# A change to a kernel

A Trainium2 kernel in Tile. Each change is traced through the code before it is run; then its result is given, and at the end why.

## The inputs

From the reference program:

~~~python
D_MODEL = 1024
BATCH = 1
SEQ = 512
DEPTH = 2
GRID_W = 64
CTX_LEN = 256
HEAD_DIM = 128
N_HEADS = D_MODEL // HEAD_DIM
N_KV_HEADS = N_HEADS // 4
Q_GROUP = N_HEADS // N_KV_HEADS
Q_BLOCK = 128
ATTN_SCALE = HEAD_DIM ** -0.5
ROPE_THETA = 10000.0
ROPE_PAIRS = HEAD_DIM // 4
CONV_WIDTH = 31
CONV_CH = D_MODEL
POOL_WINDOWS = (2, 4, 8, 16)
POOL_GROUPS = len(POOL_WINDOWS)
POOL_CH = D_MODEL
POOL_GROUP_CH = POOL_CH // POOL_GROUPS
N_BRANCH = 3
D_FF = 2816
FFN_CONV_WIDTH = 3
N_MOD = 6
ATTN_W = N_HEADS * HEAD_DIM
KV_W = N_KV_HEADS * HEAD_DIM
Q_END = ATTN_W
K_END = Q_END + KV_W
V_END = K_END + KV_W
CONV_END = V_END + 2 * CONV_CH
POOL_END = CONV_END + POOL_CH
D_IN = POOL_END + N_BRANCH * D_MODEL
DEEPNORM_ALPHA = (2 * DEPTH) ** 0.25
DEEPNORM_BETA = (8 * DEPTH) ** -0.25
LN_EPS = 1e-5
RMS_EPS = 1e-6
N_MIXERS = 4
HEAD_DIM_2 = 64
ROPE_THETA_2 = 500000.0
ROT_DIM = HEAD_DIM_2 // 4
NEG_INF = -1e30
DIL_PAIRS = ((128, 1), (512, 4), (2048, 16))
BAND_BLOCK = 64
def setup_inputs(seed=0):
    out = dict(first_inputs(seed))
    for name, value in second_inputs(seed + 1).items():
        if name != "x":
            out[name + "_2"] = value
    return out
def setup_inputs(seed=0):
    import zlib
    import numpy as np
    out = dict(_drawn_inputs(seed))
    spreads = {}
    factors = {'ctx': 8.0,
     'c_ctx': 5.827,
     'b_ada': 4.867,
     'b_in': 8.0,
     'q_gain': 8.0,
     'k_gain': 8.0,
     'conv_dw_b': 8.0,
     'conv_ln_g': 8.0,
     'conv_ln_b': 8.0,
     'conv_pw_b': 8.0,
     'pool_scale': 6.956,
     'b_out': 7.724,
     'ffn_dw_b': 8.0,
     'a_norm_2': 8.0,
     'b_norm_2': 8.0,
     'b_q_norm_2': 8.0,
     'b_kv_norm_2': 8.0,
     'ple_norm_2': 8.0,
     'final_norm_2': 2.791}
    for name, (base, spread) in spreads.items():
        noise = np.random.default_rng([zlib.crc32(name.encode()), seed]).standard_normal(out[name].shape)
        drawn = base * np.exp(spread * noise) if base else spread * noise
        out[name] = jnp.asarray(drawn.astype(out[name].dtype))
    for name, factor in factors.items():
        out[name] = (out[name] * factor).astype(out[name].dtype)
    return out
~~~

## The kernel

This version passes the check below. Parts that the changes do not touch are left out, as marked.

~~~python
import math
from contextlib import ExitStack
import numpy as np
import concourse.bass as bass
import concourse.tile as tile
from concourse import mybir
from concourse.masks import make_identity
F32 = mybir.dt.float32
F32R = mybir.dt.float32r
BF16 = mybir.dt.bfloat16
ALU = mybir.AluOpType
AF = mybir.ActivationFunctionType
AX = mybir.AxisListType
P = 128
D = 1024
KD = D // P
DEPTH = 2
LAT = 512
CTX = 256
# ... lines 20 to 30 left out
class Feat:
    def __init__(self, net, T, nch, tag="s8"):
        self.net, self.T, self.nch, self.tag = net, T, nch, tag
        self.per = 1024 // T
        self.tiles = [None] * ((nch + self.per - 1) // self.per)
    def tile(self, i):
        if self.tiles[i] is None:
# ... lines 38 to 45 left out
class Unit:
    def __init__(self, w, nk, no, rows=P):
        self.w, self.nk, self.no, self.rows = w, nk, no, rows
    def part(self, hl, k, c0, c1):
        return self.w[: self.rows, hl, k * self.no + c0 : k * self.no + c1]
# ... lines 51 to 53 left out
class Net:
    BUFS = {"s8": 11, "s4": 6, "w": 6, "raw": 3, "t2": 4, "pad": 6, "st": 16, "row": 3, "fa": 2, "colst": 2, "br": 1}
    def __init__(self, ctx, tc, A, out):
        self.tc, self.nc, self.A, self.out = tc, tc.nc, A, out
        self.pool = ctx.enter_context(tc.tile_pool(name="sb", bufs=1))
        self.psum = ctx.enter_context(tc.tile_pool(name="ps", bufs=1, space=bass.MemoryType.PSUM))
# ... lines 60 to 71 left out
    def sb(self, shape, dt, tag, bufs=None):
# ... lines 73 to 77 left out
        return self.psum.tile([P, n], F32, tag=tag, name=f"{tag}_{self.n}", bufs={"b2": 2, "mm": 3, "acc": 1}[tag])
# ... lines 79 to 102 left out
    def unit(self, src, nk, no, rows=P):
        n = nk * no
        raw = self.sb([P, 1024], F32, "raw")
        self.nc.sync.dma_start(
            raw[:rows, :n].rearrange("p (k o) -> p k o", o=no), src.rearrange("(k p) o -> p k o", p=rows)
# ... lines 108 to 111 left out
        self.split(w[:rows, 0, :n], w[:rows, 1, :n], raw[:rows, :n], self.nc.gpsimd if on_pool else None)
        return Unit(w, nk, no, rows)
    def mm(self, out, l, r, first, last):
        mm = self.nc.tensor.matmul
        mm(out, lhsT=l[0], rhs=r[0], start=first, stop=False)
        mm(out, lhsT=l[0], rhs=r[1], start=False, stop=False)
        return mm(out, lhsT=l[1], rhs=r[0], start=False, stop=last)
    def bias_rows(self, rows, mul=1.0):
        nc = self.nc
        n = 32 * len(rows)
        k = 1 if mul == 1.0 else 2
        b = self.sb([96, 512], F32R, "br")
        raw = self.sb([96, 512], F32, "t2")
        hi = self.sb([96, 512], F32R, "t2")
        for q, row in enumerate(rows):
# ... lines 127 to 129 left out
        nc.vector.scalar_tensor_tensor(out=b[:n], in0=hi[:n].bitcast(F32), scalar=self.parts[:n, 0:1], in1=raw[:n],
                                       op0=ALU.mult, op1=ALU.add)
        return [b[32 * q : 32 * q + 32, :] for q in range(len(rows))]
    def add_row(self, out, b, q, n):
        r = slice(32 * q, 32 * q + 32)
        self.nc.tensor.matmul(out, lhsT=self.ones[r], rhs=b[:, :n], start=False, stop=True)
    def fm_gemm(self, X, W, cols, cb, lead=0):
# ... lines 137 to 143 left out
        if lead:
            held = []
            for starts in cols[:lead]:
                us = [self.unit(W[: nk * P, c0 : c0 + P], nk, P) for c0 in starts]
                pss = [self.ps("mm")[:, : X.T] for _ in starts]
                products(us, pss, 0, H)
                held.append((us, pss))
            for g, (us, pss) in enumerate(held):
# ... lines 152 to 154 left out
        for g, starts in enumerate(cols):
            if g < lead:
                continue
            us = [self.unit(W[: nk * P, c0 : c0 + P], nk, P) for c0 in starts]
            pss = []
            for u in us:
                ps = self.ps("mm")[:, : X.T]
                products([u], [ps], 0, X.T)
                pss.append(ps)
            cb(g, *pss)
            yield
    def tm_units(self, W, c0, n, k0, nk):
# ... lines 167 to 170 left out
        if tail < P:
            r0 = (k0 + nk - 1) * P
            last = self.unit(W[r0 : r0 + tail, c0 : c0 + n], 1, n, tail)
            return self.tm_units(W[:r0], c0, n, k0, nk - 1) + [(last, 0)]
        while k < nk:
            m = min(per, nk - k)
            u = self.unit(W[(k0 + k) * P : (k0 + k + m) * P, c0 : c0 + n], m, n)
# ... lines 178 to 180 left out
    def tm_gemm(self, X, W, c0, n, cb, br=None, k0=0, nk=None, kw0=None, toks=None, steps=False,
                slack=1):
        nk = X.nch if nk is None else nk
        us = self.tm_units(W, c0, n, k0 if kw0 is None else kw0, nk)
        toks = toks or [lambda a, t=t: a[:, t * P : t * P + P] for t in range(X.T // P)]
        late = []
        for t, tk in enumerate(toks):
            ps = self.ps("mm")[:, :n]
            for k in range(nk):
                u, i = us[k]
                l = (tk(X.hi(k0 + k)[: u.rows]), tk(X.lo(k0 + k)[: u.rows]))
                r = [u.part(hl, i, 0, n) for hl in (0, 1)]
                self.mm(ps, l, r, k == 0, k == nk - 1 and br is None)
            if br is not None:
# ... lines 195 to 197 left out
            late.append(cb(t, ps))
            if steps:
                yield
        for i, f in enumerate(late):
# ... lines 202 to 205 left out
    def call(self, f):
        if f is not None:
            f()
    def fill(self, n):
        for _ in range(n):
            if self.filler is not None and next(self.filler, "end") == "end":
                self.filler = None
    def bcast(self, dst, row):
        self.nc.sync.dma_start(dst, row.partition_broadcast(P))
    def transpose_in(self, src, X, t):
        nc = self.nc
        for c0 in range(0, X.nch, 8):
            ps = self.ps("b2").rearrange("p (c q) -> p c q", q=P)
            n = min(8, X.nch - c0)
            for c in range(n):
                nc.tensor.transpose(ps[:, c, :], src[:, (c0 + c) * P : (c0 + c + 1) * P], self.ident)
            for i in range(0, n, X.per):
                m = min(X.per, n - i)
                T = X.tile((c0 + i) // X.per)
                tk = slice(t * P, t * P + P)
                self.split(T[:, 0, :m, tk], T[:, 1, :m, tk], ps[:, i : i + m, :])
    def rsqrt(self, out, src, scale, eps):
        n = src.shape[-1]
        nc = self.nc
        nc.gpsimd.tensor_scalar(out, src, scalar1=scale, scalar2=eps, op0=ALU.mult, op1=ALU.add)
        nc.gpsimd.tensor_tensor(out=out, in0=out, in1=self.nhalf[:, :n], op=ALU.pow)
    def ln_stats(self, halves):
        nc = self.nc
        st = self.st()
        for i, h in enumerate(halves):
            nc.vector.bn_stats(out=st[:, 6 * i : 6 * i + 6], in_=h)
        mv = self.st()
        nc.vector.bn_aggr(out=mv[:, 0:2], in_=st[:, 0:12].rearrange("p (a b) -> p a b", b=6))
        self.rsqrt(mv[:, 2:3], mv[:, 1:2], 1.0, LN_EPS)
        return mv
    def load_cols(self, l):
        nc, A = self.nc, self.A
        cols = self.sb([P, 424], F32, "cols")
        off = {}
        groups = [
            [("b_in", A["b_in"][l, 1536:7680], 48), ("dwb", A["conv_dw_b"][l], 8), ("lng", A["conv_ln_g"][l], 8),
             ("lnb", A["conv_ln_b"][l], 8), ("pwb", A["conv_pw_b"][l], 8), ("psc", A["pool_scale"][l], 8)],
            [("dww", A["conv_dw_w"][l, 0:16], 128)],
            [("dww2", A["conv_dw_w"][l, 16:31], 120)],
            [("fww", A["ffn_dw_w"][l], 66), ("fwb", A["ffn_dw_b"][l], 22)],
        ]
        c = 0
        for g in groups:
            tot = sum(n for _, _, n in g)
            stg = self.sb([P, P], F32, "colst")
            r = 0
            for name, ap, n in g:
                if len(ap.shape) == 2:
                    src = ap.rearrange("k (c p) -> (k c) p", p=P)
                else:
                    src = ap.rearrange("(c p) -> c p", p=P)
                nc.sync.dma_start(stg[r : r + n, :], src)
                off[name] = c + r
                r += n
            ps = self.ps("mm")
            nc.tensor.transpose(ps[:, :tot], stg[:tot, :], self.ident[:tot, :tot])
            nc.vector.tensor_copy(cols[:, c : c + tot], ps[:, :tot])
            c += tot
        half = self.sb([P, 48], F32, "half")
        nc.vector.tensor_scalar_mul(half[:, :32], cols[:, off["b_in"] + 8 : off["b_in"] + 40], 0.5)
        b = off["b_in"]
        nc.vector.tensor_scalar_mul(half[:, 0:8], cols[:, b + 8 : b + 16], 0.5)
        nc.vector.tensor_scalar_mul(half[:, 8:32], cols[:, b + 24 : b + 48], 0.5)
        nc.vector.tensor_scalar_mul(half[:, 32:48], cols[:, off["lng"] : off["lng"] + 16], 0.5)
        nc.vector.tensor_scalar_mul(cols[:, off["dww"] : off["dww"] + 248], cols[:, off["dww"] : off["dww"] + 248], 0.5)
        nc.vector.tensor_scalar_mul(cols[:, off["pwb"] : off["pwb"] + 8], cols[:, off["pwb"] : off["pwb"] + 8], 2.0)
        self.cl, self.off, self.half = cols, off, half
    def col(self, name, i):
        o = self.off[name] + i
        return self.cl[:, o : o + 1]
    def hcol(self, i):
        return self.half[:, i : i + 1]
    def ada_cond(self):
        nc, A = self.nc, self.A
        rows = self.sb([16, P], F32, "colst")
        nc.sync.dma_start(rows[0:8, :], A["c"][0].rearrange("(c p) -> c p", p=P))
        nc.sync.dma_start(rows[8:16, :], A["c_ctx"].rearrange("(c p) -> c p", p=P))
        ps = self.ps("mm")
        nc.tensor.transpose(ps[:, :16], rows, self.ident[:16, :16])
        s = self.sb([P, 16], F32, "cond")
        th = self.sb([P, 16], F32, "cond2")
        nc.vector.tensor_copy(s, ps[:, :16])
        nc.scalar.activation(th, s, AF.Tanh, scale=0.5)
        nc.vector.tensor_scalar_mul(s, s, 0.5)
        nc.vector.scalar_tensor_tensor(out=s, in0=th, scalar=1.0, in1=s, op0=ALU.add, op1=ALU.mult)
        self.cond = s
        self.cw = self.sb([P, KD, 4], F32R, "cw")
        for i in range(2):
            self.split(self.cw[:, :, 2 * i], self.cw[:, :, 2 * i + 1], s[:, 8 * i : 8 * i + 8])
        sel = self.A["k_sel"]
        self.sel = self.sb([32, 2], F32, "sel")
        nc.sync.dma_start(self.sel, sel)
    def ada_first(self):
# ... lines 304 to 317 stand in the diff
                for k in range(0, KD, 2):
                    raw = self.sb([P, 1024], F32, "raw" if k % 4 else "s4")
                    src = A["w_ada"][0][k * P : (k + 2) * P, D * i + 512 * n : D * i + 512 * n + 512]
                    nc.sync.dma_start(raw.rearrange("p (k o) -> p k o", o=512), src.rearrange("(k p) o -> p k o", p=P))
# ... lines 322 to 336 stand in the diff
        nc.vector.tensor_scalar(o, src, scalar1=0.5 if kind == 2 else 1.0, scalar2=1.0 if kind == 1 else 0.0,
                                op0=ALU.mult, op1=ALU.add)
    def ada(self, l, n0, n1):
        nc, A = self.nc, self.A
        if l not in self.mods:
            self.mods[l] = self.dram([2, 6, D])
        mod = self.mods[l]
        for n in range(n0, n1):
            us = self.tm_units(A["w_ada"][l], n * 512, 512, 0, KD)
            ps = self.ps("mm")
            for k in range(KD):
                u, i = us[k]
                for hl in range(2):
                    nc.tensor.matmul(ps[:4, :], lhsT=self.cw[:, k, :], rhs=u.part(hl, i, 0, 512),
                                     start=(k == 0 and hl == 0), stop=(k == KD - 1 and hl == 1))
            r = self.sb([32, 512], F32, "t2")
            nc.gpsimd.memset(r, 0.0)
            nc.sync.dma_start(r[4:5, :], A["b_ada"][l, n * 512 : n * 512 + 512].unsqueeze(0))
            nc.scalar.copy(r[0:4, :], ps[:4, :])
            ps2 = self.ps("mm")
            nc.tensor.matmul(ps2[:2, :], lhsT=self.sel, rhs=r, start=True, stop=True)
            o = self.sb([2, 512], F32, "t2")
            self.ada_out(l, n, o, ps2[:2, :], 2)
            nc.sync.dma_start(mod[:, n // 2, (n % 2) * 512 : (n % 2) * 512 + 512], o)
            yield
    def ada_vec(self, l, n0, n1):
        nc, A = self.nc, self.A
        if l not in self.mods:
            self.mods[l] = self.dram([2, 6, D])
        mod = self.mods[l]
        def finish(n, acc):
            for s, v in enumerate(acc):
                b = self.sb([1, 512], F32, "t2")
                nc.sync.dma_start(b, A["b_ada"][l, n * 512 : n * 512 + 512].unsqueeze(0))
                ps = self.ps("acc")
                nc.tensor.matmul(ps[:1, :], lhsT=self.ones128[:, 0:1], rhs=v, start=True, stop=True)
                nc.vector.tensor_add(b, b, ps[:1, :])
                self.ada_out(l, n, b, b, 1)
                nc.sync.dma_start(mod[s, n // 2, (n % 2) * 512 : (n % 2) * 512 + 512].unsqueeze(0), b)
        late = None
        for n in range(n0, n1):
            at = self.sb([P, 2, 512], F32, "s4")
            acc = [at[:, s, :] for s in range(2 if n < 4 else 1)]
            for k in range(0, KD, 2):
                raw = self.sb([P, 1024], F32, "raw")
                src = A["w_ada"][l][k * P : (k + 2) * P, n * 512 : n * 512 + 512]
                nc.sync.dma_start(raw.rearrange("p (k o) -> p k o", o=512), src.rearrange("(k p) o -> p k o", p=P))
                for i in range(2):
                    w = raw[:, i * 512 : i * 512 + 512]
                    for s, v in enumerate(acc):
                        c = self.cond[:, 8 * s + k + i : 8 * s + k + i + 1]
                        if k + i == 0:
                            nc.vector.tensor_scalar_mul(v, w, c)
                        else:
                            nc.vector.scalar_tensor_tensor(out=v, in0=w, scalar=c, in1=v, op0=ALU.mult, op1=ALU.add)
                if k == KD // 2 and late is not None:
                    finish(*late)
                yield
            late = (n, acc)
        finish(*late)
        yield
    def mod_rows(self, l, s, i):
        m = self.mods[l]
# ... lines 400 to 406 stand in the diff
            sc, sh = self.mod_rows(l, S.s, 0)
# ... lines 408 to 419 stand in the diff
        t1 = self.sb([P, 2, D], F32, "s8")
        gb, bb = t1[:, 0, :], t1[:, 1, :]
        self.bcast(gb, g)
        self.bcast(bb, b)
        r = {"g": gb, "b": bb}
        if gate is not None:
            r["gate"] = self.sb([P, D], F32, "s4")
            self.bcast(r["gate"], gate)
        if mod is not None:
            t2 = self.sb([P, 2, D], F32, "s8")
            a, sh = t2[:, 0, :], t2[:, 1, :]
            self.bcast(a, mod[0])
            self.bcast(sh, mod[1])
            tmp = self.sb([P, D], F32, "s4")
            nc.gpsimd.tensor_mul(tmp, a, bb)
            nc.gpsimd.tensor_add(sh, tmp, sh)
            nc.gpsimd.tensor_mul(a, a, gb)
            r["A"], r["B"] = a, sh
        return r
    def ln_finish(self, S, y, t, st_in, bc, xout, h_out, done=None):
        nc = self.nc
        mv = self.st()
        nc.vector.bn_aggr(out=mv[:, 0:2], in_=st_in[:, 0:12].rearrange("p (a b) -> p a b", b=6))
        self.rsqrt(mv[:, 2:3], mv[:, 1:2], 1.0, LN_EPS)
        mu, rs = mv[:, 0:1], mv[:, 2:3]
        nc.vector.scalar_tensor_tensor(out=mv[:, 3:4], in0=mu, scalar=-1.0, in1=rs, op0=ALU.mult, op1=ALU.mult)
        if done is not None:
            nc.scalar.activation(y, y, AF.Identity, scale=rs, bias=mv[:, 3:4])
            nc.vector.tensor_mul(y, y, bc["g"])
            nc.gpsimd.tensor_add(y, y, bc["b"])
            return done(t, y)
        late = None
        if "A" in bc:
            h = self.sb([P, D], F32, "s4")
            nc.vector.scalar_tensor_tensor(out=h, in0=y, scalar=mu, in1=bc["A"], op0=ALU.subtract, op1=ALU.mult)
            nc.vector.scalar_tensor_tensor(out=h, in0=h, scalar=rs, in1=bc["B"], op0=ALU.mult, op1=ALU.add)
            late = h_out(t, h)
        def residual():
            nc.scalar.activation(y, y, AF.Identity, scale=rs, bias=mv[:, 3:4])
            nc.gpsimd.tensor_mul(y, y, bc["g"])
            nc.gpsimd.tensor_add(y, y, bc["b"])
            nc.sync.dma_start(xout[t * P : t * P + P, :], y)
        if xout is not None:
            self.deferred.append(residual)
        return late
    def flush(self):
        for f in self.deferred:
            f()
        self.deferred = []
    def head_norm(self, ps, nh, gain, rope_t):
        nc = self.nc
        n = nh * P
        junk = self.sb([P, P], F32, "junk")
        ss = self.st()
        for h in range(nh):
            nc.scalar.activation(junk, ps[:, h * P : h * P + P], AF.Square, accum_out=ss[:, h : h + 1])
        self.rsqrt(ss[:, 4 : 4 + nh], ss[:, 0:nh], 1.0 / P, RMS_EPS)
        q = self.sb([P, 2, 512], F32, "s4")
        q1, a = q[:, 0, :n], q[:, 1, :n]
        for h in range(nh):
            nc.vector.scalar_tensor_tensor(out=q1[:, h * P : h * P + P], in0=ps[:, h * P : h * P + P],
                                           scalar=ss[:, 4 + h : 5 + h], in1=gain, op0=ALU.mult, op1=ALU.mult)
        if rope_t is None:
            return q1
        def heads(v):
            return v.rearrange("p (h a f i) -> p h a f i", a=2, f=2, i=32)
        def table(i):
            v = self.rope[:, rope_t, i, :].rearrange("p (a i) -> p a i", a=2)
            return v.unsqueeze(1).to_broadcast([P, nh, 2, 32])
        b = self.sb([P, 512], F32, "t2")[:, :n]
        for f in range(2):
            nc.gpsimd.tensor_mul(heads(a)[:, :, :, f, :], heads(q1)[:, :, :, f, :], table(0))
            nc.vector.tensor_mul(heads(b)[:, :, :, f, :], heads(q1)[:, :, :, 1 - f, :], table(1))
# ... lines 493 to 497 left out
        ps = self.ps("acc")[:, : nh * P].rearrange("p (h q) -> p h q", q=P)
# ... lines 499 to 503 left out
    def gains(self, l):
        nc = self.nc
        self.set_bias(l)
        self.gain = self.sb([P, 2, P], F32, "gain")
        self.bcast(self.gain[:, 0, :], self.A["q_gain"][l])
        self.bcast(self.gain[:, 1, :], self.A["k_gain"][l])
# ... lines 510 to 528 left out
    def attend(self, nt, q, kT, vs, nkeys, o_dram, sums, gap):
# ... lines 530 to 540 left out
        def output(t, h0, Ps):
            acc = self.ps("acc")[:, :256]
            pts = []
            for k0 in range(0, nkc, 2):
                pts.append(turned(Ps, k0))
# ... lines 546 to 550 left out
                for i in ([len(pts) - 2] if nkc > 2 else []) + ([len(pts) - 1] if last else []):
                    pt = pts[i]
                    for j in range(2):
                        c = slice(j * 256, j * 256 + 256)
# ... lines 555 to 560 left out
        for t in range(nt):
            qt = q(t)
            for h0 in (0, 2):
                Ps = []
                for h in (h0, h0 + 1):
                    S = self.ps("b2")
# ... lines 567 to 573 left out
                    nc.scalar.activation(Pt[:, :nkeys], S[:, :nkeys], AF.Exp, bias=s[:, 0:1], accum_out=sums(t, h))
                    Ps.append(Pt)
                gap()
                if late is not None:
# ... lines 578 to 582 left out
    def inverse_rows(self, sums, nt):
        nc = self.nc
        T = nt * P
        ps = self.ps("mm")
# ... lines 587 to 590 left out
        rows = self.dram([8, T])
        nc.sync.dma_start(rows, r[:, :T])
        return rows
    def conv_gemm(self, l, S, X, convh, chains, chains2):
# ... lines 595 to 597 left out
        def chain2(j, pad):
            o = convh(j)
            nc.scalar.activation(o, pad[:, 0:T], AF.Identity, bias=self.col("dwb", j), scale=self.col("dww", j))
# ... lines 601 to 605 left out
        def chain(j, pad):
            o = convh(j)
            nc.scalar.activation(o, pad[:, 0:T], AF.Identity, bias=self.col("dwb", j), scale=self.col("dww", j))
            for k in range(1, 31):
                yield
                nc.vector.scalar_tensor_tensor(out=o, in0=pad[:, k : k + T], scalar=self.col("dww", 8 * k + j), in1=o,
                                               op0=ALU.mult, op1=ALU.add)
# ... lines 613 to 615 left out
        for j in range(8):
# ... lines 617 to 622 left out
            nc.scalar.activation(th, ps, AF.Tanh, bias=self.hcol(j), scale=0.5)
# ... lines 624 to 628 left out
            pad = self.sb([P, T + 30], F32, "pad")
# ... lines 630 to 632 left out
            nc.scalar.activation(u, ps, AF.Identity, bias=self.col("b_in", j))
            nc.vector.scalar_tensor_tensor(out=u, in0=th, scalar=1.0, in1=u, op0=ALU.add, op1=ALU.mult)
            if j in CONV2:
                chains2.append(chain2(j, pad))
            else:
                chains.append(chain(j, pad))
            yield
    def gate1(self, l, S, X, sig):
        nc = self.nc
        def cb(j, ps):
            o = sig(j)
            nc.scalar.activation(o, ps, AF.Tanh, bias=self.hcol(16 + j), scale=0.5)
            nc.gpsimd.tensor_scalar(o, o, scalar1=0.5, scalar2=0.5, op0=ALU.mult, op1=ALU.add)
        return self.fm_gemm(X, self.A["w_in"][l], [(5632 + P * i,) for i in range(8)], cb)
    def gate0(self, l, S, X, m, o_dram, rows):
        nc = self.nc
        def cb(j, ps):
            th = self.sb([P, 512], F32, "t2")[:, : S.T]
            nc.scalar.activation(th, ps, AF.Tanh, bias=self.hcol(8 + j), scale=0.5)
# ... lines 652 to 654 left out
            self.bcast(inv, rows()[j])
            nc.gpsimd.tensor_mul(o, o, inv)
            self.mark = nc.vector.scalar_tensor_tensor(out=m(j), in0=th, scalar=1.0, in1=o, op0=ALU.add, op1=ALU.mult)
        return self.fm_gemm(X, self.A["w_in"][l], [(4608 + P * i,) for i in range(8)], cb)
    def pool_branch(self, l, S, X, m, between):
        nc, A = self.nc, self.A
        T = S.T
        def pooled(g, pl):
            w = WINDOWS[g]
            def cb(i, ps):
                j = 2 * g + i
                rc = self.sb([P, 512], F32, "t2")[:, :T]
                self.bcast(rc, A["k_rcnt_" + S.name][g])
                pad = self.sb([P, T + 30], F32, "pad")
                nc.gpsimd.memset(pad[:, 0:15], 0.0)
                nc.gpsimd.memset(pad[:, T + 15 : T + 30], 0.0)
                nc.scalar.activation(pad[:, 15 : 15 + T], ps, AF.Identity, bias=self.col("b_in", 16 + j))
# ... lines 672 to 674 left out
                    nxt = self.sb([P, T + 30], F32, "pad")
# ... lines 676 to 690 left out
        def mixed(g, pl):
            pu = self.unit(A["pool_w"][l, g], 2, 256)
            def cb(i, ps):
                j = 2 * g + i
                th = self.sb([P, 512], F32, "t2")[:, :T]
                nc.scalar.activation(th, ps, AF.Tanh, bias=self.hcol(24 + j), scale=0.5)
# ... lines 697 to 701 left out
                nc.vector.scalar_tensor_tensor(out=v, in0=th, scalar=1.0, in1=mx, op0=ALU.add, op1=ALU.mult)
                self.mark = nc.vector.scalar_tensor_tensor(out=m(j), in0=v, scalar=self.col("psc", j), in1=m(j),
                                                           op0=ALU.mult, op1=ALU.add)
            yield from self.fm_gemm(X, A["w_in"][l], [(6656 + 256 * g,), (6784 + 256 * g,)], cb)
        pls = []
        for g in range(4):
            pls.append(Feat(self, T, 2))
# ... lines 709 to 718 left out
    def conv_ln(self, l, S, convh, C):
# ... lines 720 to 723 left out
            ps = self.ps("b2")
# ... lines 725 to 737 left out
        for j in range(KD):
# ... lines 739 to 742 left out
            nc.scalar.activation(th, h, AF.Tanh, bias=self.hcol(40 + j), scale=self.hcol(32 + j))
            nc.scalar.activation(h, h, AF.Identity, bias=self.col("lnb", j), scale=self.col("lng", j))
            nc.vector.scalar_tensor_tensor(out=h, in0=th, scalar=1.0, in1=h, op0=ALU.add, op1=ALU.mult)
            self.split(C.hi(j), C.lo(j), h)
            yield
    def pointwise(self, l, S, C, sig, m, M):
        nc = self.nc
        def cb(j, ps):
            v = self.sb([P, 512], F32, "t2")[:, : S.T]
            nc.vector.scalar_tensor_tensor(out=v, in0=ps, scalar=self.col("pwb", j), in1=sig(j), op0=ALU.add, op1=ALU.mult)
# ... lines 753 to 755 left out
    def chunked(self, T, tag="s8"):
        per = 2048 // T
        tiles = [None] * (KD // per)
        def get(c):
            i = c // per
            if tiles[i] is None:
# ... lines 762 to 766 left out
    def ytiles(self):
        ys = {}
        def get(t):
            if t // 2 not in ys:
                ys[t // 2] = self.sb([P, 2, D], F32, "s8")
            return ys[t // 2][:, t % 2, :]
        return get
    def out_ln(self, S, M, W, bias, bc, xin, xout, h_out):
# ... lines 775 to 777 left out
        for n in range(2):
            cs = slice(n * 512, n * 512 + 512)
            def cb(t, ps, n=n, cs=cs):
                xt = self.sb([P, 512], F32, "t2")
                nc.sync.dma_start(xt, xin[t * P : t * P + P, cs])
                yt = y(t)
                nc.vector.tensor_mul(yt[:, cs], ps, bc["gate"][:, cs])
                nc.vector.scalar_tensor_tensor(out=yt[:, cs], in0=xt, scalar=ALPHA, in1=yt[:, cs], op0=ALU.mult, op1=ALU.add)
                nc.vector.bn_stats(out=sts[t][:, 6 * n : 6 * n + 6], in_=yt[:, cs])
                return self.ln_finish(S, yt, t, sts[t], bc, xout, h_out) if n == 1 else None
            yield from self.tm_gemm(M, W, n * 512, 512, cb, br=(bias[n], n),
                                    slack=1 + n)
        self.flush()
    def ffn(self, l, S, X, bc, xin, xout, h_out, done=None, y=None, lead=False, before_last=None):
        nc, A = self.nc, self.A
# ... lines 793 to 795 left out
        def up(H, j0, j1):
            def cb(i, pa, pu):
                j = j0 + i
                pad = self.sb([P, T + 30], F32, "pad")
# ... lines 800 to 803 left out
                nc.vector.tensor_scalar(a, pad[:, 0:T], scalar1=self.col("fww", j), scalar2=self.col("fwb", j),
                                        op0=ALU.mult, op1=ALU.add)
                for k in (1, 2):
                    nc.vector.scalar_tensor_tensor(out=a, in0=pad[:, k : k + T], scalar=self.col("fww", 22 * k + j), in1=a,
                                                   op0=ALU.mult, op1=ALU.add)
                th = self.sb([P, 512], F32, "t2")[:, :T]
                nc.scalar.activation(th, a, AF.Tanh, scale=0.5)
                nc.vector.scalar_tensor_tensor(out=a, in0=th, scalar=1.0, in1=a, op0=ALU.add, op1=ALU.mult)
# ... lines 812 to 816 left out
        def down(H, gi, j0, j1):
            if gi == 1:
                gate.append(self.sb([P, D], F32, "s4"))
                self.bcast(gate[0], self.gate_row(l, S.s, 1))
            for n in range(2):
                cs = slice(n * 512, n * 512 + 512)
                def cb(t, ps, n=n, cs=cs):
# ... lines 824 to 827 left out
                    if gi == 1:
                        nc.vector.tensor_add(yt[:, cs], yt[:, cs], ps)
                        xt = self.sb([P, 512], F32, "t2")
                        nc.sync.dma_start(xt, xin[t * P : t * P + P, cs])
                        nc.gpsimd.tensor_mul(yt[:, cs], yt[:, cs], gate[0][:, cs])
                        nc.vector.scalar_tensor_tensor(out=yt[:, cs], in0=xt, scalar=ALPHA, in1=yt[:, cs], op0=ALU.mult, op1=ALU.add)
                        return None
                    b = bc()
# ... lines 836 to 841 left out
        for gi, (j0, j1) in enumerate(groups):
            H = Feat(self, T, j1 - j0)
            yield from up(H, j0, j1)
            if before_last is not None and gi == len(groups) - 1:
# ... lines 846 to 848 left out
    def rms_norm(self, xt, g):
        st = self.st()
        h = self.sb([P, D], F32, "s4")
        self.nc.scalar.activation(h, xt, AF.Square, accum_out=st[:, 0:1])
        self.rsqrt(st[:, 1:2], st[:, 0:1], 1.0 / D, RMS_EPS)
        self.nc.vector.scalar_tensor_tensor(out=h, in0=xt, scalar=st[:, 1:2], in1=g, op0=ALU.mult, op1=ALU.mult)
# ... lines 855 to 857 left out
    def add_out(self, X, W, x, done, k0=0, nk=None, kw0=None):
        nc = self.nc
        for n in range(2):
            cs = slice(n * 512, n * 512 + 512)
            def cb(t, ps, n=n, cs=cs):
                nc.vector.tensor_add(x(t)[:, cs], x(t)[:, cs], ps)
                if n == 1 and done is not None:
                    return done(t, x(t))
            yield from self.tm_gemm(X, W, n * 512, 512, cb, k0=k0, nk=nk, kw0=kw0,
                                    slack=2 if n and done is not None else 1)
    def mlp(self, i, x, X, done):
        nc, A = self.nc, self.A
# ... lines 870 to 879 left out
    def ple_proj(self, i):
        nc, A = self.nc, self.A
# ... lines 882 to 887 left out
        self.pj[i] = self.dram([LAT, D])
        for n in range(2):
            cs = slice(n * 512, n * 512 + 512)
# ... lines 891 to 895 left out
    def ple(self, i, x, X, done):
        nc, A = self.nc, self.A
        for n in range(2):
            cs = slice(n * 512, n * 512 + 512)
            def cb(t, ps, n=n, cs=cs):
# ... lines 901 to 904 left out
                nc.vector.scalar_tensor_tensor(out=th, in0=th, scalar=1.0, in1=pj, op0=ALU.add, op1=ALU.mult)
# ... lines 906 to 909 left out
    def rope_small(self, v, r, cos, sin):
# ... lines 911 to 914 left out
        def bc(a):
            return a.unsqueeze(1).to_broadcast([P, nh, a.shape[-1]])
        nc.vector.tensor_mul(t1, v[:, :, 0 : 2 * r], bc(cos))
        nc.vector.tensor_mul(t2[:, :, 0:r], v[:, :, r : 2 * r], bc(sin[:, 0:r]))
        nc.vector.tensor_mul(t2[:, :, r : 2 * r], v[:, :, 0:r], bc(sin[:, r : 2 * r]))
        nc.vector.tensor_add(v[:, :, 0 : 2 * r], t1, t2)
    def mixer_a(self, x, X, done):
        nc, A = self.nc, self.A
# ... lines 923 to 935 left out
        def project(g):
            tk = [toks(g, t) for t in range(4)]
            T = []
            for which in range(2):
# ... lines 940 to 952 left out
                T.append(dst)
# ... lines 954 to 957 left out
        def scores(g, t):
# ... lines 959 to 974 left out
            for h0 in range(0, 5, 2 * hpb):
                hs = list(range(h0, min(5, h0 + 2 * hpb)))
                S = self.ps("b2")
                at = {h: S[:, 512 * (h % 2) + nk * ((h - h0) // 2) :][:, :nk] for h in hs}
                for h in hs:
                    r = slice(64 * (h % 2), 64 * (h % 2) + 64)
# ... lines 981 to 988 left out
                for h in hs:
                    nc.scalar.activation(Pt[:, h, :nk], at[h], AF.Exp, bias=row[:, 320 + h : 321 + h],
                                         accum_out=row[:, 325 + h : 326 + h])
            return g, t, kts, L, row, Pt
        def values(g, t, kts, L, row, Pt):
# ... lines 994 to 997 left out
                tp = self.ps("b2")
# ... lines 999 to 1005 left out
            for h in range(5):
                for c, kt in enumerate(kts):
# ... lines 1008 to 1020 left out
            nc.vector.tensor_tensor(out=e, in0=mn.unsqueeze(1).to_broadcast([P, 3, 5]), in1=nm, op=ALU.subtract)
# ... lines 1022 to 1026 left out
            nc.vector.tensor_mul(e, e, mn.unsqueeze(1).to_broadcast([P, 3, 5]))
            h = self.sb([P, D], F32, "s4")
            nc.gpsimd.memset(h[:, 960:1024], 0.0)
            heads = lambda v: v.rearrange("p (h d) -> p h d", d=64)
            for i in range(2):
                nc.gpsimd.tensor_mul(heads(h[:, 320 * i + 320 : 320 * i + 640]), heads(L[:, i, 0:320]),
                                     e[:, i, :].unsqueeze(2).to_broadcast([P, 5, 64]))
            nc.vector.tensor_mul(heads(h[:, 0:320]), heads(o[:, :320]), e[:, 2, :].unsqueeze(2).to_broadcast([P, 5, 64]))
            return lambda: self.transpose_in(h, OT, t)
        def attention(g):
            late, prev = None, None
            for t in range(4):
                cur = scores(g, t)
                yield
                if prev is not None:
                    nxt = values(*prev)
                    if late is not None:
# ... lines 1044 to 1048 left out
            for f in (late, nxt):
                if f is not None:
# ... lines 1051 to 1058 left out
    def mixer_b(self, x, X, done):
        nc, A = self.nc, self.A
# ... lines 1061 to 1065 left out
        self.bcast(gb[:, 0:256], A["b_q_norm_2"][0])
        self.bcast(gb[:, 256:384], A["b_kv_norm_2"][0])
        CQ, CK = Feat(self, LAT, 2), Feat(self, LAT, 2)
        KT = [self.sb([P, 2, 2, 512], F32R, "s8") for _ in range(2)]
        def cb(t, ps):
# ... lines 1071 to 1081 left out
            self.rope_small(z[:, 448:480].unsqueeze(1), 16, rp[:, t, 0:32], rp[:, t, 32:64])
            nc.gpsimd.tensor_copy(z[:, 480:512], z[:, 448:480])
            def late():
                tk = slice(t * P, t * P + P)
# ... lines 1086 to 1093 left out
        r = slice(64, P)
# ... lines 1095 to 1103 left out
        def group(hg):
            raw = self.sb([P, 1024], F32, "raw")
# ... lines 1106 to 1118 left out
            for t in range(4):
                ps = self.ps("mm")[:, :256]
                tk = slice(t * P, t * P + P)
# ... lines 1122 to 1130 left out
            q = self.sb([P, 512], F32, "raw")
# ... lines 1132 to 1141 left out
        def scores(h, t):
# ... lines 1143 to 1155 left out
            nc.scalar.activation(p, S, AF.Exp, bias=s[:, 0:1], accum_out=s[:, 1:2])
# ... lines 1157 to 1159 left out
            tp = self.ps("b2")
# ... lines 1161 to 1168 left out
        def values(h, kc, acc, parts):
            hi, lo = parts
            _, _, V = heads[h // 4]
            c = slice((h % 4 // 2) * P, (h % 4 // 2) * P + P)
            for j in range(2):
                self.mm(acc, (V[:, 0, kc + j, c], V[:, 1, kc + j, c]),
                        (hi[:, j * 512 : j * 512 + 512], lo[:, j * 512 : j * 512 + 512]), kc + j == 0, kc + j == 3)
            if kc == 2:
                r = slice(64 * (h % 2), 64 * (h % 2) + 64)
                self.split(OT.hi(h // 2)[r], OT.lo(h // 2)[r], acc[r, :])
        def prepare(h):
            if h < 16 and h % 4 == 0:
                group(h // 4)
        prepare(0)
        for h in range(2):
            query(h)
            key(h)
        self.fill(2)
        for t in range(4):
            scores(0, t)
            self.fill(1)
        last = None
        for h in range(16):
            if h < 15:
                scores(h + 1, 0)
                scores(h + 1, 1)
            if last is not None:
                values(*last)
            if h < 14:
                prepare(h + 2)
                query(h + 2)
            a = turned(h, 0)
            if h < 15:
                scores(h + 1, 2)
                scores(h + 1, 3)
            if h < 14:
                key(h + 2)
            b = turned(h, 2)
            acc = self.ps("acc")
            values(h, 0, acc, a)
            last = (h, 2, acc, b)
            yield
        values(*last)
        yield from self.add_out(OT, A["b_w_o_2"][0], x, done)
class RmsTo:
    def __init__(self, net, g, tag="gbc"):
        self.net, self.g, self.tag, self.bc, self.feat = net, g, tag, None, None
    @property
    def X(self):
        if self.feat is None:
            self.feat = Feat(self.net, LAT, KD)
        return self.feat
    def step(self, t, xt):
        net = self.net
        if self.bc is None:
            self.bc = net.sb([P, D], F32, self.tag)
            net.bcast(self.bc, self.g)
        h = net.rms_norm(xt, self.bc)
        return lambda: net.transpose_in(h, self.X, t)
def run(*gens):
    for g in gens:
        for _ in g:
            pass
def weave(*gens):
    live = [list(g) for g in gens]
    while live:
        for e in list(live):
            e.append(0) if len(e) == 2 else None
            e[2] += e[1]
            while e[2] >= 1:
                e[2] -= 1
                if next(e[0], "end") == "end":
                    live.remove(e)
                    break
def first_block(net, stop=None):
    nc, A = net.nc, net.A
    lat, cx = Stream("lat", 0, LAT), Stream("ctx", 1, CTX)
# ... lines 1246 to 1252 stand in the diff
        with net.tc.issue_after(net.mark.ins):
            while n > 0 and chains:
                for c in list(chains[:2]):
                    if next(c, "end") == "end":
                        chains.remove(c)
                    n -= 1
    def mix(l, S, X, kT, vs, nkeys, rope, bc_mod, xin, xout, h_out, before_out=None, extra=None):
        od = net.dram([P, KD, S.T])
        m = net.chunked(S.T)
        convh = net.chunked(S.T)
        chains, chains2 = [], []
        conv = net.conv_gemm(l, S, X, convh, chains, chains2)
        for _ in range(FRONT[S.nt]):
            next(conv)
        def gap():
            for _ in range(GAP[S.nt]):
                if len(chains) < net.BUFS["pad"]:
                    with net.tc.issue_after(net.pe_mark.ins):
                        next(conv, None)
        def attn():
            for kv in range(2):
                qt = {}
                def dst(t, qt=qt):
                    if t // 2 not in qt:
                        qt[t // 2] = net.sb([P, 2, 2, 4, P], F32R, "s8")
                    return qt[t // 2][:, t % 2]
                yield from net.q_half(l, X, kv, rope, dst)
                yield from net.attend(S.nt, dst, kT[kv], lambda kc, kv=kv: vs(kc, kv), nkeys,
                                      lambda t, h, kv=kv: od[:, 4 * kv + h : 4 * kv + h + 2, t * P : t * P + P],
                                      lambda t, h, kv=kv: sums[:, t, 4 * kv + h : 4 * kv + h + 1], gap)
        n = 0
        net.mark = net.pe_mark = None
        sums = net.sb([P, S.nt, 8], F32, "sums")
        net.pool_share = 2
        for _ in attn():
            n += 1
            chain_work(chains, RATE[S.nt])
            chain_work(chains2, 5)
            if extra is not None and n % 2 == 0:
                next(extra, None)
        sig = net.chunked(S.T)
        rows = net.inverse_rows(sums, S.nt)
        bout = net.bias_rows([A["b_out"][l, 512 * i : 512 * i + 512] for i in range(2)], 2.0)
        def rest():
            yield from conv
            yield from net.pool_branch(l, S, X, m, net.gate0(l, S, X, m, od, lambda: rows))
        for _ in rest():
            chain_work(chains, 10)
            chain_work(chains2, 3)
            if extra is not None:
                next(extra, None)
        chain_work(chains, 1000)
        chain_work(chains2, 1000)
        C = Feat(net, S.T, KD)
        weave((net.conv_ln(l, S, convh, C), 1.5), (net.gate1(l, S, X, sig), 1))
        M = Feat(net, S.T, KD)
        bc = net.ln_prep(A["ln1_g"][l], A["ln1_b"][l], bc_mod, net.gate_row(l, S.s, 0))
        run(net.pointwise(l, S, C, sig, m, M))
        net.pool_share = 0
        if before_out is not None:
            before_out()
        run(net.out_ln(S, M, A["w_out"][l], bout, bc, xin, xout, h_out))
    xd = {(S.name, i): net.dram([S.T, D]) for S in (lat, cx) for i in range(3)}
    hd = {k: net.dram([S.T, D]) for k, S in (("c0", cx), ("l0", lat), ("c1", cx))}
    def h_dram(dst):
        def f(t, h):
            nc.sync.dma_start(dst[t * P : t * P + P, :], h)
        return f
    def h_feat(X):
        def f(t, h):
            return lambda: net.transpose_in(h, X, t)
        return f
    def reload(S, src):
        X = Feat(net, S.T, KD)
        for t in range(S.nt):
            h = net.sb([P, D], F32, "s4")
            nc.sync.dma_start(h, src[t * P : t * P + P, :])
            net.transpose_in(h, X, t)
        return X
    def keys(l):
        kv = [net.sb([P, 2048], F32R, "s8") for _ in range(2)]
        kT = [k[:, :1536].rearrange("p (h t) -> p h t", h=2) for k in kv]
        Vc = [k[:, 1536:].rearrange("p (t d) -> p t d", t=2) for k in kv]
        return kT, lambda hl, t: Vc[hl][:, t, :]
    def lat_keys(l, X, kT, Vc):
        Vl = net.sb([P, 2, 4, 256], F32R, "s8")
        run(net.kv(l, X, kT, lambda hl, t: Vl[:, hl, t, :], CTX, True))
        def vs(kc, kv):
            c = slice(kv * P, kv * P + P)
            return [(Vc(hl, kc) if kc < 2 else Vl[:, hl, kc - 2, :])[:, c] for hl in (0, 1)]
        return vs
    def bc_of(l, S, nxt):
        memo = []
        def f():
            if not memo:
# ... lines 1348 to 1354 stand in the diff
    run(net.kv(0, Xc, kT, Vc, 0, False))
    Xl = []
    mix(0, cx, Xc, kT, lambda kc, kv: [Vc(hl, kc)[:, kv * P : kv * P + P] for hl in (0, 1)], CTX, False,
        net.mod_rows(0, 1, 1), c0, xd["ctx", 0], h_dram(hd["c0"]),
        before_out=lambda: Xl.append(net.first_h(lat, x0, 0)), extra=net.ada(0, 4, 12))
    Xl = Xl[0]
    net.set_bias(0)
    vs = lat_keys(0, Xl, kT, Vc)
    Xcf = []
    mix(0, lat, Xl, kT, vs, LAT + CTX, True, net.mod_rows(0, 0, 1), x0, xd["lat", 0], h_dram(hd["l0"]),
        before_out=lambda: Xcf.append(reload(cx, hd["c0"])))
    if stop == "mix0":
        return xd["lat", 0], xd["ctx", 0]
    Xlf = []
    net.pool_share = 2
    weave((net.ffn(0, cx, Xcf[0], bc_of(0, cx, True), xd["ctx", 0], None, h_dram(hd["c1"]),
                   before_last=lambda: Xlf.append(reload(lat, hd["l0"]))), 1),
          (net.ada_vec(1, 0, 4), 0.75))
    net.pool_share = 0
    Xf = Xlf[0]
    X1 = Feat(net, LAT, KD)
    weave((net.ffn(0, lat, Xf, bc_of(0, lat, True), xd["lat", 0], xd["lat", 1], h_feat(X1)), 1),
          (net.ada_vec(1, 4, 12), 1.25))
    if stop == "ffn0":
        return xd["lat", 1], hd["c1"]
    net.load_cols(1)
    net.gains(1)
    kT, Vc = keys(1)
    vs = lat_keys(1, X1, kT, Vc)
    Xc1 = reload(cx, hd["c1"])
    run(net.kv(1, Xc1, kT, Vc, 0, False))
    Xf = Feat(net, LAT, KD)
    mix(1, lat, X1, kT, vs, LAT + CTX, True, net.mod_rows(1, 0, 1), xd["lat", 1], xd["lat", 2], h_feat(Xf))
    if stop == "mix1":
        return xd["lat", 2], None
    if stop == "ffn1":
        xf = net.dram([LAT, D])
        run(net.ffn(1, lat, Xf, bc_of(1, lat, False), xd["lat", 2], xf, None))
        return xf, None
    x = net.ytiles()
    norm = net.rms_to(A["a_norm_2"][0], "s4")
    net.filler = net.ple_proj(0)
    run(net.ffn(1, lat, Xf, bc_of(1, lat, False), xd["lat", 2], None, None, norm.step, x, lead=True))
    net.fill(100)
    return x, norm.X
def second_block(net, x, X, out, stop=None):
    nc, A = net.nc, net.A
    A = net.A
    def store(t, xt):
        nc.sync.dma_start(out[t * P : t * P + P, :], xt)
    for i in range(DEPTH):
        norm = net.rms_to(A["mlp_norm_2"][i])
        tap = store if stop == f"s_mix{i}" else norm.step
        net.filler = net.ple_proj(i) if i else None
        run(net.mixer_a(x, X, tap) if i == 0 else net.mixer_b(x, X, tap))
        if stop == f"s_mix{i}":
            return
        net.fill(100)
        X = norm.X
        norm = net.rms_to(A["ple_norm_2"][i])
        tap = store if stop == f"s_mlp{i}" else norm.step
        run(net.mlp(i, x, X, tap))
        if stop == f"s_mlp{i}":
            return
        X = norm.X
        if i == DEPTH - 1:
            g = net.sb([P, D], F32, "s4")
            net.bcast(g, A["final_norm_2"])
            def last(t, xt):
                store(t, net.rms_norm(xt, g))
            tap = last
        else:
            norm = net.rms_to(A["b_norm_2"][0])
            tap = norm.step
        run(net.ple(i, x, X, tap))
        X = norm.X
def build(nc, arrays, stop=None):
    A = {}
    for name, a in arrays.items():
        A[name] = nc.dram_tensor(f"in_{name}", list(a.shape), mybir.dt.from_np(a.dtype), kind="ExternalInput").ap()
    out = nc.dram_tensor("out_0_dram", [1, LAT, D], F32, kind="ExternalOutput").ap()
    with tile.TileContext(nc, schedule_with_timeline_sim=True) as tc, ExitStack() as ctx:
        net = Net(ctx, tc, A, out)
# ... lines 1438 to 1488 left out
~~~

## The check

Each version is built for the chip and then run in the instruction-level simulator with its race detector on. The run must end, and the outputs must be finite and agree with the reference within bounds. A version can fail by a data race, a semaphore race, a deadlock, NaN or inf, wrong values, a read of memory that it has not written, or a refusal by the build. The simulator fills memory that was never written with NaN and refuses most reads of bytes that still belong to an earlier tile. Tile gives a tile its slot at its first write; tiles of one tag take their slots in the order in which the code first writes them, while other ready work may be reordered; a deadlock over slots is found when the kernel is built.

## Change 1, to the kernel above

~~~diff
--- before.py
+++ after.py
@@ -304,14 +304,14 @@
         nc, A = self.nc, self.A
         rep = self.sb([P, KD, P], F32, "s4")
         for i in range(2):
-            nc.gpsimd.tensor_copy(rep[:, :, 64 * i : 64 * i + 64],
+            nc.vector.tensor_copy(rep[:, :, 64 * i : 64 * i + 64],
                                   self.cond[:, 8 - 8 * i : 16 - 8 * i].unsqueeze(2).to_broadcast([P, KD, 64]))
         bias = self.sb([P, 2, D], F32, "s8")
-        self.bcast(bias, A["b_ada"][0, 0 : 2 * D].rearrange("(i d) -> i d", i=2))
         bc = self.sb([P, 2, D], F32, "s8")
         rows = self.sb([P, 2, D], F32, "s8")
         mod = self.mods[0] = self.dram([2, 6, D])
-        for i in range(2):
+        top, low = slice(0, 64), slice(64, 128)
+        for i in (1, 0):
             ps = self.ps("b2")
             for n in range(2):
                 c = slice(512 * n, 512 * n + 512)
@@ -322,15 +322,18 @@
                     for j in range(2):
                         nc.tensor.matmul(ps[:, c], lhsT=rep[:, k + j, :], rhs=raw[:, 512 * j : 512 * j + 512],
                                          start=k + j == 0, stop=k + j == KD - 1)
-                h = slice(0, 64)
-                for o in (bc[0:64, 1 - i, c], bc[64:128, 1 - i, c]):
-                    nc.vector.scalar_tensor_tensor(out=o, in0=ps[h, c], scalar=float(i), in1=bias[h, i, c],
+                if n == 0:
+                    self.bcast(bias[:, i], A["b_ada"][0, i * D : i * D + D])
+                for o in (bc[top, 1 - i, c], bc[low, 1 - i, c]):
+                    nc.vector.scalar_tensor_tensor(out=o, in0=ps[top, c], scalar=float(i), in1=bias[top, i, c],
                                                    op0=ALU.add, op1=ALU.add)
-            h = slice(64, 128)
-            nc.vector.scalar_tensor_tensor(out=rows[h, i], in0=ps[h], scalar=float(i), in1=bias[h, i],
-                                           op0=ALU.add, op1=ALU.add)
-            nc.sync.dma_start(mod[0, i, :].unsqueeze(0), rows[64:65, i])
-        return bc
+            def rest(ps=ps, i=i):
+                nc.vector.scalar_tensor_tensor(out=rows[low, i], in0=ps[low], scalar=float(i), in1=bias[low, i],
+                                               op0=ALU.add, op1=ALU.add)
+                nc.sync.dma_start(mod[0, i, :].unsqueeze(0), rows[64:65, i])
+            if i:
+                rest()
+        return bc, rest
     def ada_out(self, l, n, o, src, nrow):
         nc = self.nc
         kind = (n // 2) % 3
@@ -400,7 +403,7 @@
         return m[s, 3 * i + 1, :], m[s, 3 * i, :]
     def gate_row(self, l, s, i):
         return self.mods[l][s, 3 * i + 2, :]
-    def first_h(self, S, x, l, bc=None):
+    def first_h(self, S, x, l, bc=None, then=None):
         nc = self.nc
         if bc is None:
             bc = self.sb([P, 2, D], F32, "s8")
@@ -408,12 +411,23 @@
             self.bcast(bc[:, 0, :], sc)
             self.bcast(bc[:, 1, :], sh)
         X = Feat(self, S.T, KD)
+        xs = []
         for t in range(S.nt):
             xt = self.sb([P, D], F32, "s4")
             nc.sync.dma_start(xt, x[t * P : t * P + P, :])
-            nc.vector.tensor_mul(xt, xt, bc[:, 0, :])
-            nc.vector.tensor_add(xt, xt, bc[:, 1, :])
-            self.transpose_in(xt, X, t)
+            for n in range(2):
+                c = slice(512 * n, 512 * n + 512)
+                nc.vector.tensor_mul(xt[:, c], xt[:, c], bc[:, 0, c])
+            xs.append(xt)
+        for n in range(2):
+            for t, xt in enumerate(xs):
+                c = slice(512 * n, 512 * n + 512)
+                nc.vector.tensor_add(xt[:, c], xt[:, c], bc[:, 1, c])
+                if n and then is not None:
+                    then()
+                    then = None
+                if n:
+                    self.transpose_in(xt, X, t)
         return X
     def ln_prep(self, g, b, mod, gate):
         nc = self.nc
@@ -1246,7 +1260,7 @@
     x0, c0 = A["x"][0], A["ctx"][0]
     net.consts()
     net.ada_cond()
-    bc0 = net.ada_first()
+    first = net.ada_first()
     def chain_work(chains, n):
         if net.mark is None:
             return
@@ -1348,7 +1362,7 @@
                 memo.append(net.ln_prep(A["ln2_g"][l], A["ln2_b"][l], net.mod_rows(l + 1, S.s, 0) if nxt else None, None))
             return memo[0]
         return f
-    Xc = net.first_h(cx, c0, 0, bc0)
+    Xc = net.first_h(cx, c0, 0, *first)
     net.gains(0)
     net.load_cols(0)
     kT, Vc = keys(0)
~~~

### Trace

1. The hunks, in order.
 - `ada_first`, `rep` fill: `nc.gpsimd.tensor_copy` becomes `nc.vector.tensor_copy`. Source is `self.cond`, destination is `rep` (tag "s4").
 - `ada_first`, bias load: one DMA for both rows becomes one `self.bcast(bias[:, i], ...)` per `i`, in the `n == 0` trip.
 - `ada_first`, loop: order is `(1, 0)`; `top` and `low` name the two partition halves.
 - `ada_first`, tail: the `rows`/`mod` work moves into `rest(ps=ps, i=i)`, called at once for `i = 1` and returned for `i = 0`. PSUM tag "b2".
 - `first_h`: new argument `then`; all `xt` tiles ("s4") are loaded and multiplied in halves, then added in halves; `then()` runs before the first transpose.
 - `first_block`: `bc0` becomes `first`, passed as `*first`.

2. The copy on VectorE. `rep[:, :, 64 * i : 64 * i + 64]` is [128, 8, 64] F32 in SBUF; the source is [128, 8] with a zero-step last dimension. There is one SBUF input, both operands start at partition 0, and neither is in PSUM. `cond` is written by the earlier `scalar_tensor_tensor(out=s, ...)` in `ada_cond`. The operand is legal, and Tile orders it after that write and before the matmuls reading `rep`.

3. Is every bias byte written before it is read? Trip `i = 1`, `n = 0` issues `self.bcast(bias[:, 1], A["b_ada"][0, 1024:2048])`, a [128, 1024] destination from a one-dimensional row of 1024, the form used in `self.bcast(gb, g)`. The next lines read `bias[0:64, 1, 0:512]`. Trip `n = 1` reads `bias[0:64, 1, 512:1024]`, covered by the same DMA. `rest` reads `bias[64:128, 1]`, also covered. Trip `i = 0` does the same with `b_ada[0, 0:1024]`. The old load filled row `i` from `b_ada[i*D : i*D+D]`, so the values are unchanged.

4. Can the bias DMA, placed after the raw loads, stall the SP queue in a cycle? For `n = 0` four raw loads come first (k = 0 "s4", 2 "raw", 4 "s4", 6 "raw"). Later raw loads wait for slots released by matmuls, and those matmuls need only `rep` and `raw`, not `bias`. The bias DMA needs only its own slot. No wait leads back to it.

5. Are the halves and rows still right under the reversed order? `rep` columns 0..63 take `cond[:, 8:16]`, which is `c_ctx`; columns 64..127 take `cond[:, 0:8]`, which is `c`. So `ps[top]` is the context, `ps[low]` the latent. For `i = 1`, `bc[top, 0, c]` and `bc[low, 0, c]` receive `ps + 1.0 + bias`: the scale. For `i = 0`, `bc[.., 1, c]` receives `ps + 0.0 + bias`: the shift. `first_h` multiplies by `bc[:, 0]` and adds `bc[:, 1]`. Each matmul group starts with `start=k + j == 0` in its own 512-column bank, so the order of `i` does not touch accumulation.

6. Operands on VectorE. Each `scalar_tensor_tensor` has `in0` in PSUM and `in1` in SBUF, so it takes one PSUM tensor, as the Trainium skill's PSUM page requires, and only one SBUF tensor, so its rule about two SBUF inputs in different quadrants does not apply. The output at partitions 64..127 from inputs at 0..63 is the same shift as in the removed line.

7. What does the closure capture? `ps=ps, i=i` are bound at definition. For `i = 1`, `if i: rest()` runs immediately: `rows[64:128, 1]` is written and `rows[64:65, 1]` goes to `mod[0, 1, :]`. For `i = 0` the name `rest` holds the version with `ps` of the last trip, `i = 0`. `return bc, rest` unpacks to `bc` and `then`. The last trip's closure is the right one to return.

8. Does the deferred `rest` deadlock over "b2", which has 2 buffers? Tile A is `ps` for `i = 1`, tile B for `i = 0`. A is finished after its `rest()`, before `first_h`. In `first_h`, `cx` has `nt = 2`. Trip `n = 1, t = 0`: add, then `then()` reads `ps[low]` of B, then `then = None`, then `transpose_in` takes the third "b2" tile, in A's slot. Trip `t = 1` takes a fourth, in B's slot, after B's last read. B's last reader is already in program order ahead of every new "b2" tile. The wait runs only backward, so it closes.

9. Are `bias` and `rows` reused before `rest` reads them? Between `return bc, rest` and `then()` no "s8" tile is first written: `Feat` allocates only in `X.tile`, called within `transpose_in`, which follows `then()`. Their releases depend on the accessors in `rest`, which precede any newcomer. A bank race is likewise excluded: B's matmuls precede the read and Tile orders same-bank access of two engines.

10. Are `mod[0, 0, :]` and `mod[0, 1, :]` there when read? The first read is `first_h(lat, x0, 0)` in `before_out`, through `mod_rows(0, 0, 0)`. Both DMAs were traced long before: `rest` for `i = 0` runs within `Xc = net.first_h(cx, c0, 0, *first)`. The body of `self.dram` is left out; the relation of writer and reader in program order is unchanged.

11. The arithmetic in `first_h`. For each `t`, halves 0:512 and 512:1024 are multiplied in place; the add loop visits half 0 for all `t`, then half 1. At `n = 1` both halves of tile `t` are complete before `transpose_in(xt, X, t)`. For `cx` this gives t = 0, 1; for `lat` t = 0..3. Every element gets one multiply and one add. The values match.

12. Do four live `xt` tiles exceed "s4" with 6 slots? In the `cx` call two are live, after `rep` and the raws, all of which release without `first_h`. In the `lat` call four are live at once. `ln_prep` ran before: `gate` is held until `out_ln`, and `tmp` ends with its last GpSimd add. So the held set is 1 + 4 = 5 of 6. The four release when their transposes finish, needing "b2" and "s8" only. Earlier "s4" users printed (`q` in `head_norm`) end in the attention phase. Later ones, `h` of `ln_finish`, are written after. Some "s4" uses in left-out lines are not visible, but `conv_ln` and `pointwise` have been run to their end by then.

13. Is "s8" pressure changed in the `lat` call? With 11 slots: `keys` 2, `ln_prep` 2, `M` 2 (T = 256, four chunks per tile), `bc` 1, `X` 4 (T = 512, two per tile) gives 11. The new order finishes `bc` sooner relative to the transposes of later tiles, since all adds for half 0 come first; `bc` still has its last read at t = 3's add, which does not depend on `out_ln`. Those adds do not need any tile after X, so `ytiles` can get `bc`'s slot.

14. Weighing. Every moved read has its writer ahead of it, no tag grows, and the only lengthened lifetimes are B in "b2" (step 8) and the `xt` tiles (step 12). The riskiest new access is the postponed read of `ps[low]` in `rest`; it is closed by `then()` standing before `self.transpose_in(xt, X, t)`. The forecast is a pass, with the residual risk in "s4" holders among left-out lines.

Verdict before the run: it passes the check (chance of passing: 92 in 100).

### Result

The version passed the check.

## Why change 1 passed

A near version deadlocked:

~~~text
DeadlockException: Deadlock detected!
Tile pad_292_1585 (needed by I-1586, InstMemset from kernel.py::644) is waiting for a slot of tag 'pad' of pool 'aux0' (bufs=6); all of that tag's slots are held by pad_147_731, pad_165_846, pad_195_1007, pad_210_1115, pad_274_1470, pad_94_457.
Tile gain_2093_13831 (needed by I-13832, InstDMACopy from kernel.py::214) is waiting for a slot of tag 'gain' of pool 'aux0' (bufs=1); all of that tag's slots are held by gain_55_246.
Tile b2_48_204 (needed by I-205, InstMatmult from kernel.py::221) is waiting for a slot of tag 'b2' of pool 'ps' (bufs=2); all of that tag's slots are held by b2_19_108, b2_28_146.
[cut]
~~~

From that version to this one:

~~~diff
--- before.py
+++ after.py
@@ -311,5 +311,4 @@
         rows = self.sb([P, 2, D], F32, "s8")
         mod = self.mods[0] = self.dram([2, 6, D])
-        held = []
         top, low = slice(0, 64), slice(64, 128)
         for i in (1, 0):
@@ -329,10 +328,10 @@
                     nc.vector.scalar_tensor_tensor(out=o, in0=ps[top, c], scalar=float(i), in1=bias[top, i, c],
                                                    op0=ALU.add, op1=ALU.add)
-            held.append((ps, i))
-        def rest():
-            for ps, i in held:
+            def rest(ps=ps, i=i):
                 nc.vector.scalar_tensor_tensor(out=rows[low, i], in0=ps[low], scalar=float(i), in1=bias[low, i],
                                                op0=ALU.add, op1=ALU.add)
                 nc.sync.dma_start(mod[0, i, :].unsqueeze(0), rows[64:65, i])
+            if i:
+                rest()
         return bc, rest
     def ada_out(self, l, n, o, src, nrow):
@@ -425,8 +424,9 @@
                 c = slice(512 * n, 512 * n + 512)
                 nc.vector.tensor_add(xt[:, c], xt[:, c], bc[:, 1, c])
+                if n and then is not None:
+                    then()
+                    then = None
                 if n:
                     self.transpose_in(xt, X, t)
-        if then is not None:
-            then()
         return X
     def ln_prep(self, g, b, mod, gate):
~~~

The weakest place is the second PSUM tile of `ada_first`: its `low` half is read by the returned `rest`, while tag "b2" has 2 buffers and `transpose_in` takes a new "b2" tile. In the passing version `if i:` / `rest()` reads the first tile at once. `then()` then stands before `self.transpose_in(xt, X, t)`, so the last reads of both tiles precede the first transpose.

The near version kept both pairs with `held.append((ps, i))` and called `then()` after the loops. Its message shows exactly that: `b2_48_204`, needed by I-205, an `InstMatmult`, waits while `b2_19_108` and `b2_28_146` hold both slots.

Ready reads could have been reordered ahead, so a second link is needed. Likely it is `rows`: its first write is in `rest`, and `rows` shares tag "s8" with the tiles of `X`, which are first written from those transposes. Tiles of a tag are first written in code order, so `rows` waited for `X`, `X` for the transposes, and they for `rest`. The printed message is cut and does not show this "s8" link. The other waits are likely consequences.

The deciding rules, first-write slots and order within a tag, come from the check's description; the two buffers are in the code.

On a chip. No chip run of this version is shown, and a pass in the simulator leaves that open.

The trace in hindsight. Step 8 decided it, by placing the last reader of the second tile ahead of every new "b2" tile. It did not name the "s8" order of `rows` against `X`, which the early `rest()` also settles.

Step 13 is false in "The new order finishes `bc` sooner relative to the transposes of later tiles": in both orders the last read of `bc` is the add for t = 3, after the transposes of t = 2. Its sum 2 + 2 + 2 + 1 + 4 = 11 recounts.

Step 14 is false in "the only lengthened lifetimes": `bias` and `rows` are also held until `then()`.

Steps 10 and 12 lean on left-out lines. The pass settles the "s4" doubt for the build and the simulator.

To carry over. When the last read of a pool tile is deferred in a closure and its tag has no slot to spare, check that the closure runs before the next tiles needing that tag's slots, or that nothing in it, such as a tile it writes first, stands behind tiles waiting on those slots.
